# A change to a kernel

A Trainium2 kernel in Tile. Each change is traced through the code before it is run; then its result is given, and at the end why.

## The inputs

From the reference program:

~~~python
D_MODEL = 2048
BATCH = 1
SEQ = 256
DEPTH = 2
GRID_W = 64
HEAD_DIM = 128
N_HEADS = 16
N_KV = 4
GROUP = N_HEADS // N_KV
Q_WIDTH = N_HEADS * HEAD_DIM
KV_WIDTH = N_KV * HEAD_DIM
AXIS_DIM = HEAD_DIM // 2
ROPE_THETA = 10000.0
Q_BLOCK = 128
N_FOURIER_GROUPS = 4
FOURIER_GROUP_DIM = 256
F_WIDTH = N_FOURIER_GROUPS * FOURIER_GROUP_DIM
IN_WIDTH = Q_WIDTH + 2 * KV_WIDTH + F_WIDTH
N_BRANCHES = 2
MEM_TOKENS = 256
X_HEADS = 4
X_HEAD_DIM = 128
X_WIDTH = X_HEADS * X_HEAD_DIM
D_FF = 5632
CONV_WIDTH = 3
EPS = 1e-6
kernel_name = "hybrid_gqa_fourier_memxattn_convffn_encoder"
_drawn_inputs = setup_inputs
def setup_inputs(seed: int = 0) -> dict:
    key = jax.random.key(seed)
    ks = jax.random.split(key, 24)
    L = DEPTH
    def dense(k, shape, fan_in):
        return jax.random.normal(k, shape, jnp.float32) * (fan_in ** -0.5)
    def gain(k, shape):
        return 1.0 + 0.02 * jax.random.normal(k, shape, jnp.float32)
    return {
        'x': jax.random.normal(ks[0], (BATCH, SEQ, D_MODEL), jnp.float32),
        'mem': jax.random.normal(ks[1], (BATCH, MEM_TOKENS, D_MODEL), jnp.float32),
        'mix_pre_g': gain(ks[2], (L, D_MODEL)),
        'w_in': dense(ks[3], (L, D_MODEL, IN_WIDTH), D_MODEL),
        'q_norm_g': gain(ks[4], (L, HEAD_DIM)),
        'k_norm_g': gain(ks[5], (L, HEAD_DIM)),
        'w_attn_o': dense(ks[6], (L, Q_WIDTH, D_MODEL), Q_WIDTH),
        'w_four_o': dense(ks[7], (L, F_WIDTH, D_MODEL), F_WIDTH),
        'w_gate': dense(ks[8], (L, D_MODEL, N_BRANCHES * D_MODEL), D_MODEL),
        'b_gate': 0.01 * jax.random.normal(ks[9], (L, N_BRANCHES * D_MODEL), jnp.float32),
        'w_mix_o': dense(ks[10], (L, D_MODEL, D_MODEL), D_MODEL),
        'mix_post_g': gain(ks[11], (L, D_MODEL)),
        'xa_pre_g': gain(ks[12], (L, D_MODEL)),
        'mem_norm_g': gain(ks[13], (L, D_MODEL)),
        'w_xq': dense(ks[14], (L, D_MODEL, X_WIDTH), D_MODEL),
        'w_xkv': dense(ks[15], (L, D_MODEL, 2 * X_WIDTH), D_MODEL),
        'w_xo': dense(ks[16], (L, X_WIDTH, D_MODEL), X_WIDTH),
        'xa_post_g': gain(ks[17], (L, D_MODEL)),
        'ffn_pre_g': gain(ks[18], (L, D_MODEL)),
        'w_up': dense(ks[19], (L, D_MODEL, 2 * D_FF), D_MODEL),
        'conv_w': dense(ks[20], (L, CONV_WIDTH, 2 * D_FF), CONV_WIDTH),
        'conv_b': 0.01 * jax.random.normal(ks[21], (L, 2 * D_FF), jnp.float32),
        'w_down': dense(ks[22], (L, D_FF, D_MODEL), D_FF),
        'ffn_post_g': gain(ks[23], (L, D_MODEL)),
    }
def setup_inputs(seed=0):
    import zlib
    import numpy as np
    out = dict(_drawn_inputs(seed))
    spreads = {}
    factors = {'q_norm_g': 8.0,
     'k_norm_g': 8.0,
     'b_gate': 8.0,
     'mix_post_g': 2.939,
     'xa_pre_g': 3.614,
     'xa_post_g': 3.38,
     'ffn_pre_g': 2.933,
     'conv_b': 6.088,
     'ffn_post_g': 4.243}
    for name, (base, spread) in spreads.items():
        noise = np.random.default_rng([zlib.crc32(name.encode()), seed]).standard_normal(out[name].shape)
        drawn = base * np.exp(spread * noise) if base else spread * noise
        out[name] = __import__('jax').numpy.asarray(drawn.astype(out[name].dtype))
    for name, factor in factors.items():
        out[name] = (out[name] * factor).astype(out[name].dtype)
    return out
~~~

## The kernel

This version passes the check below.

~~~python
from contextlib import ExitStack
import numpy as np
import concourse.bass as bass
import concourse.tile as tile
from concourse import mybir
from concourse._compat import with_exitstack
F32 = mybir.dt.float32
F32R = mybir.dt.float32r
AF = mybir.ActivationFunctionType
ALU = mybir.AluOpType
AX = mybir.AxisListType
PSUM = bass.MemoryType.PSUM
P = 128
D = 2048
T = 256
L = 2
KT = D // P
NH = 16
NKV = 4
GRP = NH // NKV
DFF = 5632
NQ = 4
QK = DFF // P // NQ
EPS = 1e-6
UW = 2048
HW = 1024
O_MIXPRE, O_MIXPOST, O_XAPRE, O_MEMG, O_XAPOST, O_FFNPRE, O_FFNPOST = range(0, 112, 16)
O_BG, O_CW0, O_CW1, O_CW2, O_CB, O_QG, O_KG, NPAR = 112, 144, 232, 320, 408, 496, 497, 498
C_ID, C_COS, C_SIN, NCON = 0, 128, 384, 640
C_T1, C_CC, C_SC, NDFT = 0, 512, 1024, 1536
@with_exitstack
def encoder(ctx: ExitStack, tc: tile.TileContext, t, out):
    nc = tc.nc
    def pool(name, bufs=1, **kw):
        return ctx.enter_context(tc.tile_pool(name=name, bufs=bufs, **kw))
    cp = pool("const")
    big = pool("big")
    wp = pool("weights", 2)
    t1 = pool("tmp1", 5)
    t2 = pool("tmp2", 5)
    sm = pool("small", 4)
    ps_mm = pool("ps_mm", 4, space=PSUM)
    ps_sc = pool("ps_sc", 2, space=PSUM)
    ps_pt = pool("ps_pt", 1, space=PSUM)
    ps_pv = pool("ps_pv", 1, space=PSUM)
    ones = cp.tile([P, P], F32, tag="ones", name="ones")
    nc.vector.memset(ones, 1.0)
    eps_t = cp.tile([P, 1], F32, tag="eps", name="eps_t")
    nc.vector.memset(eps_t, EPS)
    zero_t = cp.tile([P, 2], F32, tag="zero", name="zero_t")
    nc.vector.memset(zero_t, 0.0)
    con = cp.tile([P, NCON], F32, tag="con", name="con")
    ident = con[:, C_ID : C_ID + P]
    cos_t = con[:, C_COS : C_COS + T]
    sin_t = con[:, C_SIN : C_SIN + T]
    pars = [cp.tile([P, NPAR], F32, tag=f"par{l}", name=f"par{l}") for l in range(L)]
    X = big.tile([P, KT, T], F32, tag="X", name="X")
    def load_x(k, n):
        nc.sync.dma_start(X[:, k : k + n], t["x"][:, k * T : (k + n) * T].rearrange("p (k n) -> p k n", k=n))
    def tmp1(name, dt=F32):
        return t1.tile([P, T], dt, tag="t1", name=name)
    def tmp2(name, dt=F32):
        return t2.tile([P, 2, T], dt, tag="t2", name=name)
    def psum(name):
        return ps_mm.tile([P, 512], F32, tag="mm", name=name)
    def psum_pv(name):
        return ps_pv.tile([P, 512], F32, tag="pv", name=name)
    def psum_pt(name):
        return ps_pt.tile([P, 512], F32, tag="pt", name=name)
    def load(src, n=UW, loads=1):
        w = wp.tile([P, UW], F32, tag="w32", name="w32")
        m = n // loads
        for c in range(0, n, m):
            nc.sync.dma_start(w[:, c : c + m], src[:, c : c + m])
        return w
    class Unit:
        def __init__(self, src, n=UW, w=None):
            self.n = n
            self.w = load(src, n) if w is None else w
            self.parts = []
        def split(self, pieces=None):
            for c in range(HW * len(self.parts), self.n, HW):
                if pieces == 0:
                    break
                pieces = pieces and pieces - 1
                m = min(HW, self.n - c)
                hi = wp.tile([P, HW], F32R, tag="whi", name="whi", bufs=4)
                nc.scalar.copy(hi[:, :m], self.w[:, c : c + m])
                lo = wp.tile([P, HW], F32R, tag="wlo", name="wlo", bufs=4)
                nc.vector.tensor_sub(lo[:, :m], self.w[:, c : c + m], hi[:, :m].bitcast(F32))
                self.parts.append((hi, lo))
        def __call__(self, col, width=P):
            hi, lo = self.parts[col // HW]
            c = col % HW
            return hi[:, c : c + width], lo[:, c : c + width]
    def unit(src, n=UW):
        w = Unit(src, n)
        w.split()
        return w
    def block(ps, w, col, a, first, last):
        hi, lo = w(col)
        nc.tensor.matmul(ps, hi, a, start=first, stop=False, skip_group_check=True)
        nc.tensor.matmul(ps[:, :T], lo, a[:, 0:T], start=False, stop=last, skip_group_check=True)
    def block_merged(ps, w, col, a, first, last):
        hi, lo = w(col)
        for i, (x, y) in enumerate(((hi, a[:, :T]), (hi, a[:, T:]), (lo, a[:, :T]))):
            nc.tensor.matmul(ps[:, :T], x, y, start=first and i == 0, stop=last and i == 2)
    def flat(a, kt):
        return a[:, kt].rearrange("p s n -> p (s n)")
    def ws_chunk(src, A, nkt, name="ws", blk=block, between=None):
        w = unit(src, nkt * P)
        ps = psum(name)
        for k in range(nkt):
            blk(ps, w, k * P, flat(A, k), k == 0, k == nkt - 1)
            if k == 8 and between is not None:
                between()
        return ps
    def ko_ws(src, A, dst):
        w = Unit(src[0])
        w.split(1)
        yield
        w.split()
        yield
        pss = [psum(f"ko{j}") for j in range(4)]
        for g in range(4):
            ahead = unit(src[g + 1]) if g < 3 else None
            yield
            for k in range(4):
                kt = 4 * g + k
                for j in range(4):
                    block_merged(pss[j], w, k * 512 + j * P, flat(A, kt), kt == 0, kt == KT - 1)
            w = ahead
            if g == 3:
                for j in range(4):
                    nc.scalar.copy(dst[j], pss[j][:, :T])
            yield
    def ko_as(src, A, pss, w0=None):
        w = Unit(src[0], w=w0)
        w.split(1)
        yield
        w.split()
        yield
        pss += [psum(f"as{j}") for j in range(2)]
        for g in range(4):
            ahead = unit(src[g + 1]) if g < 3 else None
            yield
            for k in range(4):
                kt = 4 * g + k
                hi, lo = w(k * 512, 512)
                for j in range(2):
                    ah = A[:, kt, 0, j * P : (j + 1) * P]
                    al = A[:, kt, 1, j * P : (j + 1) * P]
                    nc.tensor.matmul(pss[j], ah, hi, start=kt == 0, stop=False)
                    nc.tensor.matmul(pss[j], ah, lo, start=False, stop=False)
                    nc.tensor.matmul(pss[j], al, hi, start=False, stop=kt == KT - 1)
            w = ahead
            yield
    def run(gen):
        for _ in gen:
            pass
    def merge(ps, dst):
        b = tmp1("half")
        nc.scalar.copy(b, ps[:, T : 2 * T])
        nc.vector.tensor_add(dst, ps[:, :T], b)
    def split(src, dst):
        nc.scalar.copy(dst[:, 0], src)
        nc.vector.tensor_sub(dst[:, 1], src, dst[:, 0].bitcast(F32))
    def scaled_split(src, gain, dst):
        nc.scalar.activation(dst[:, 0], src, AF.Copy, scale=gain)
        return nc.vector.scalar_tensor_tensor(
            out=dst[:, 1], in0=src, scalar=gain, in1=dst[:, 0].bitcast(F32), op0=ALU.mult, op1=ALU.subtract
        )
    class Sums:
        def __init__(self, name, ps, ahead):
            self.acc = sm.tile([P, 2, T], F32, tag="acc", name=name, bufs=2)
            self.ps = ps
            self.ahead = ahead
            self.n = self.seen = 0
            self.waiting = []
        def add(self, src):
            pair = len(src.shape) == 3
            if self.n < 2 and not (self.n and pair):
                sq = self.acc if pair else self.acc[:, self.n]
            else:
                sq = tmp2("sq") if pair else tmp1("sq1")
            nc.scalar.activation(sq, src, AF.Square)
            if 1 < self.n < self.ahead:
                acc = self.acc if pair else self.acc[:, self.n % 2]
                nc.gpsimd.tensor_add(acc, acc, sq)
            self.n += 2 if pair else 1
            if self.n == self.ahead:
                nc.gpsimd.tensor_add(self.acc[:, 0], self.acc[:, 0], self.acc[:, 1])
                self.waiting.append((self.acc[:, 0], self.n))
            elif self.n > self.ahead:
                self.waiting += [(sq[:, 0], 1), (sq[:, 1], 1)] if pair else [(sq, 1)]
        def flush(self):
            if self.seen == 0 and self.waiting:
                nc.tensor.matmul(self.ps[:, 0:2], ones, zero_t, start=True, stop=False, skip_group_check=True)
            for a, n in self.waiting:
                self.seen += n
                for j in range(2):
                    nc.tensor.matmul(
                        self.ps[:, j : j + 1],
                        a[:, j * P : (j + 1) * P],
                        ones[:, 0:1],
                        start=False,
                        stop=self.seen == KT,
                        skip_group_check=True,
                    )
            self.waiting = []
    def rstd(ps):
        s = sm.tile([P, 2], F32, tag="std_t", name="std_t")
        root = nc.scalar.activation(s, ps[:, 0:2], AF.Sqrt, scale=1.0 / D, bias=eps_t)
        r = sm.tile([P, 2], F32, tag="rstd_t", name="rstd_t")
        nc.vector.reciprocal(r, s)
        return r, root
    def spread(r, ps):
        n = r.shape[1]
        for j in range(n):
            dg = sm.tile([P, P], F32, tag="dg", name="dg", bufs=2)
            i = nc.vector.tensor_scalar_mul(dg, ident, r[:, j : j + 1])
            nc.tensor.matmul(ps[:, j * P : (j + 1) * P], ones, dg, start=True, stop=True, skip_group_check=True)
        return i
    def rsqrt(v, name):
        shape = list(v.shape)
        r = sm.tile(shape, F32, tag=f"{name}_r", name="r", bufs=1)
        nc.scalar.activation(r, v, AF.Sqrt)
        nc.vector.reciprocal(r, r)
        a = sm.tile(shape, F32, tag=f"{name}_a", name="a", bufs=1)
        nc.vector.scalar_tensor_tensor(out=a, in0=v, scalar=-0.5, in1=r, op0=ALU.mult, op1=ALU.mult)
        nc.vector.tensor_mul(a, a, r)
        nc.vector.scalar_tensor_tensor(out=r, in0=a, scalar=1.5, in1=r, op0=ALU.add, op1=ALU.mult)
        return r
    def sqrt_ahead(src):
        j = sm.tile([P, 1], F32, tag="junk", name="junk")
        nc.scalar.activation(j, src, AF.Sqrt)
    class Pre:
        def __init__(self, sums):
            self.sums = sums
        def tokens(self, eps=False):
            self.sums.flush()
            self.t, _ = rstd(self.sums.ps)
            if eps:
                self.et = sm.tile([P, 2], F32, tag="et", name="et", bufs=2)
                nc.vector.tensor_scalar(
                    self.et, self.sums.ps[:, 0:2], EPS / D, EPS * EPS, op0=ALU.mult, op1=ALU.add
                )
        def everywhere(self):
            ps = self.sums.ps
            spread(self.t, ps[:, T:])
            self.b = sm.tile([P, T], F32, tag="rb", name="rb", bufs=1)
            nc.scalar.copy(self.b, ps[:, T:])
    def post_pre(y, ysum, gains, A, feed, fill=None):
        if fill is not None:
            next(fill)
        if feed is not None:
            next(feed)
        ysum.flush()
        ps = ysum.ps
        rt, root = rstd(ps)
        diag = spread(rt, ps[:, T:])
        if fill is not None:
            next(fill)
        if A is not None:
            sums = Sums("acc_pre", psum_pt("ps_pre"), KT)
        R = ps[:, T:]
        for k in range(0, KT, 2):
            for i in range(2 if k == 0 and A is not None else 1):
                kk = slice(i, i + 1) if k == 0 and A is not None else slice(k, k + 2)
                m = kk.stop - kk.start
                d = tmp2("dx")
                nc.vector.tensor_mul(d[:, :m], y[:, kk], R[:, None, :].to_broadcast([P, m, T]))
                on_pool = k > 0 if A is not None else k % 8 != 2 and k != 14
                (nc.gpsimd if on_pool else nc.vector).tensor_add(X[:, kk], X[:, kk], d[:, :m])
                if k == 0 and i == 0:
                    R = tmp1("rb_post")
                    nc.scalar.copy(R, ps[:, T:])
                if A is not None:
                    for c in range(kk.start, kk.stop):
                        lo = scaled_split(X[:, c], gains[c], A[:, c])
                        if c == 0 or c % 4 == 1 or c % 4 == 3:
                            with tc.issue_after(lo.ins):
                                next(feed)
            if A is not None:
                if k >= 4:
                    sums.add(X[:, k - 4 : k - 2])
                if k == 6 and fill is not None:
                    run(fill)
            else:
                nc.sync.dma_start(out[:, k * T : (k + 2) * T].rearrange("p (k n) -> p k n", k=2), X[:, k : k + 2])
        if A is not None:
            for k in (KT - 4, KT - 2):
                sums.add(X[:, k : k + 2])
        return None if A is None else Pre(sums)
    def att_scores(q, k, qs):
        sc = ps_sc.tile([P, 2, T], F32, tag="sc", name="sc")
        for j in range(2):
            nc.tensor.matmul(sc[:, j], q[:, j * P : (j + 1) * P], k, start=True, stop=True)
        mx = sm.tile([P, 2], F32, tag="mx", name="mx")
        nc.vector.tensor_reduce(mx, sc, axis=AX.X, op=ALU.max)
        nb = sm.tile([P, 2], F32, tag="nb", name="nb")
        nc.vector.scalar_tensor_tensor(out=nb, in0=mx, scalar=-1.0, in1=qs, op0=ALU.mult, op1=ALU.mult)
        e = tmp2("e")
        su = sm.tile([P, 2], F32, tag="su", name="su")
        for j in range(2):
            nc.scalar.activation(
                e[:, j], sc[:, j], AF.Exp, scale=qs[:, j : j + 1], bias=nb[:, j : j + 1], accum_out=su[:, j : j + 1]
            )
        ri = sm.tile([P, 2], F32, tag="ri", name="ri")
        nc.vector.reciprocal(ri, su)
        for j in range(2):
            nc.vector.tensor_scalar_mul(e[:, j], e[:, j], ri[:, j : j + 1])
        return e
    def att_out(h, e, v, o):
        pt = psum_pt("pt").rearrange("p (k n) -> p k n", k=2)
        for kt in range(2):
            for j in range(2):
                nc.tensor.transpose(pt[:, kt, j * P : (j + 1) * P], e[:, j, kt * P : (kt + 1) * P], ident)
        et = tmp2("et")
        nc.scalar.copy(et, pt)
        pv = psum_pv("pv")
        for kt in range(2):
            nc.tensor.matmul(pv[:, :T], v(kt), et[:, kt], start=kt == 0, stop=kt == 1)
        nc.scalar.copy(o[:, h, 0], pv[:, :T])
        nc.vector.tensor_sub(o[:, h, 1], pv[:, :T], o[:, h, 0].bitcast(F32))
    def gains_of(p_, g0):
        return [p_[:, g0 + k : g0 + k + 1] for k in range(KT)]
    def operand(name):
        return big.tile([P, KT, 2, T], F32R, tag="A", name=name)
    sqrt_ahead(eps_t)
    par = pars[0]
    nc.sync.dma_start(par[:, :O_MIXPOST], t["par"][0][:, :O_MIXPOST])
    load_x(0, 2)
    w0 = load(t["w_vu"][0, 0, 0], loads=2)
    load_x(2, 2)
    nc.sync.dma_start(par[:, O_MIXPOST:], t["par"][0][:, O_MIXPOST:])
    A = operand("A_mix")
    pss_v = []
    feed = ko_as(t["w_vu"][0, 0], A, pss_v, w0)
    gains = gains_of(par, O_MIXPRE)
    sums = Sums("acc_x", psum_pt("ps_pre"), KT)
    for k in range(KT):
        if k % 4 == 0 and k < 12:
            load_x(k + 4, 4)
        scaled_split(X[:, k], gains[k], A[:, k])
        if k == 1:
            next(feed)
            next(feed)
        if k % 2:
            sums.add(X[:, k - 1 : k + 1])
            next(feed)
    nc.sync.dma_start(con, t["con"])
    pre = Pre(sums)
    for l in range(1, L):
        nc.sync.dma_start(pars[l], t["par"][l])
    rm_b = rm_t = None
    for l in range(L):
        qkvu = big.tile([P, 32, T], F32, tag="C", name="qkvu")
        q_r, k_r = qkvu[:, 0:16], qkvu[:, 16:20]
        v_s = qkvu[:, 20:24].rearrange("p (k a) n -> p k (a n)", k=2)
        u_s = qkvu[:, 24:32].rearrange("p (k a) n -> p k (a n)", k=2)
        hb = sm.tile([P, 2 * KT], F32, tag="hb", name="hb", bufs=1)
        nc.vector.tensor_scalar_mul(hb, par[:, O_BG : O_BG + 2 * KT], 0.5)
        def token_major(pss, dst):
            for j in range(2):
                nc.scalar.activation(dst(j), pss[j], AF.Copy, scale=pre.t[:, j : j + 1])
        pss = []
        feed = ko_as(t["w_vu"][l, 1], A, pss)
        for _ in range(4):
            next(feed)
        pre.tokens(True)
        token_major(pss_v, lambda j: v_s[:, j])
        run(feed)
        token_major(pss, lambda j: u_s[:, j, 0:512])
        pss = []
        run(ko_as(t["w_vu"][l, 2], A, pss))
        pre.everywhere()
        token_major(pss, lambda j: u_s[:, j, 512:1024])
        def rope(raw, g, dst):
            x2 = tmp2("x2")
            for a, b in ((0, 32), (32, 0), (64, 96), (96, 64)):
                nc.scalar.activation(x2[a : a + 32], raw[b : b + 32], AF.Copy, scale=par[b : b + 32, g : g + 1])
            nc.vector.scalar_tensor_tensor(
                out=dst, in0=raw, scalar=par[:, g : g + 1], in1=cos_t[:, None, :].to_broadcast([P, 2, T]),
                op0=ALU.mult, op1=ALU.mult,
            )
            nc.vector.tensor_mul(x2, x2, sin_t[:, None, :].to_broadcast([P, 2, T]))
            nc.vector.tensor_add(dst, dst, x2)
        def heads(w, i, n, g, dst):
            raw = tmp2("raw")
            for j in range(2):
                merge(ws_chunk(w[j], A, KT, name="qk"), raw[:, j])
                if j == 0:
                    yield
            sq = tmp2("hsq")
            nc.scalar.activation(sq, raw, AF.Square)
            rope(raw, g, dst)
            yield
            ps = psum_pv("ps_h")
            for a in range(2):
                for j in range(2):
                    nc.tensor.matmul(
                        ps[:, 2 * a + j : 2 * a + j + 1],
                        sq[:, a, j * P : (j + 1) * P],
                        ones[:, 0:1],
                        start=True,
                        stop=True,
                    )
            nc.vector.scalar_tensor_tensor(
                out=n[:, i : i + 2],
                in0=ps[:, 0:4].rearrange("p (a j) -> p a j", a=2),
                scalar=1.0 / P,
                in1=pre.et[:, None, :].to_broadcast([P, 2, 2]),
                op0=ALU.mult,
                op1=ALU.add,
            )
        kn = sm.tile([P, NKV, 2], F32, tag="kn", name="kn", bufs=1)
        qs = sm.tile([P, NH, 2], F32, tag="qs", name="qs", bufs=1)
        pairs = [(j, kn, O_KG, k_r, 0) for j in range(0, NKV, 2)] + [(j, qs, O_QG, q_r, NKV) for j in range(0, NH, 2)]
        before = None
        for j, n, g, dst, w0 in pairs:
            this = heads([t["w_qk"][l, w0 + j + i] for i in range(2)], j, n, g, dst[:, j : j + 2])
            next(this)
            if before is not None:
                run(before)
            next(this)
            before = this
            if n is qs and j == 0:
                kn = rsqrt(kn, "kn")
            if n is qs and j in (2, 4):
                i = j - 2
                ps = psum_pt("ps_kn")
                spread(kn[:, i : i + 2].rearrange("p a j -> p (a j)"), ps)
                kk = k_r[:, i : i + 2]
                nc.vector.tensor_mul(kk, kk, ps.rearrange("p (a n) -> p a n", a=2))
        dft = wp.tile([P, UW], F32, tag="w32", name="dft")
        nc.sync.dma_start(dft[:, :NDFT], t["dft"])
        dft_s = dft[:, C_T1 : C_T1 + 2 * T].rearrange("p (k n) -> p k n", k=2)
        dft_c = dft[:, C_CC : C_CC + 2 * T].rearrange("p (k n) -> p k n", k=2)
        dft_n = dft[:, C_SC : C_SC + 2 * T].rearrange("p (k n) -> p k n", k=2)
        F = big.tile([P, 8, 2, T], F32R, tag="F", name="F")
        def tokens(g):
            ab = tmp2("ab")
            ps = psum("dft1")
            for c in range(2):
                for k in range(2):
                    nc.tensor.matmul(
                        ps[:, c * T : (c + 1) * T],
                        u_s[:, k, (2 * g + c) * P : (2 * g + c + 1) * P],
                        dft_s[:, k],
                        start=k == 0,
                        stop=k == 1,
                    )
            nc.scalar.copy(ab.rearrange("p a n -> p (a n)"), ps)
            return ab
        def channels(g, ab):
            for m in range(2):
                ps = psum("dft2")
                for lo, hi, tab2 in ((0, 129, dft_c), (129, 256, dft_n)):
                    for k in range(2):
                        nc.tensor.matmul(
                            ps[:, lo:hi],
                            tab2[:, k, m * P : (m + 1) * P],
                            ab[:, k, lo:hi],
                            start=k == 0,
                            stop=k == 1,
                        )
                even = tmp1("even")
                nc.scalar.copy(even[:, :129], ps[:, :129])
                f = tmp1("f")
                nc.vector.tensor_sub(f[:, 1:128], even[:, 1:128], ps[:, 129:256])
                nc.vector.tensor_add(f[:, 255:128:-1], even[:, 1:128], ps[:, 129:256])
                nc.vector.tensor_copy(f[:, 0:129:128], even[:, 0:129:128])
                split(f, F[:, 2 * g + m])
        ab = [tokens(0)]
        run(before)
        for g in range(1, 4):
            ab.append(tokens(g))
            channels(g - 1, ab[g - 1])
        qs = rsqrt(qs, "qs")
        nc.vector.tensor_scalar_mul(qs, qs, float(P) ** -0.5)
        channels(3, ab[3])
        O = big.tile([P, NH, 2, T], F32R, tag="B", name="O")
        e = [None] * (NH + 1)
        for h in range(NH + 1):
            if h < NH:
                e[h] = att_scores(q_r[:, h], k_r[:, h // GRP], qs[:, h])
            if h:
                j = (h - 1) // GRP
                att_out(h - 1, e[h - 1], lambda kt, j=j: v_s[:, kt, j * P : (j + 1) * P], O)
        M = big.tile([P, KT, 2, T], F32R, tag="C", name="M")
        fw = None
        for c in range(KT):
            gate = []
            for b in range(2):
                g = tmp1("gate")
                merge(ws_chunk(t["w_g"][l, 2 * c + b], A, KT, name="g"), g)
                nc.vector.tensor_mul(g, g, pre.b)
                gate.append(g)
                nc.scalar.activation(g, g, AF.Tanh, scale=0.5, bias=hb[:, b * KT + c : b * KT + c + 1])
            if c % 2 == 0:
                fw = unit(t["w_fo"][l, c // 2])
            ps = psum("f")
            for k in range(8):
                block(ps, fw, (c % 2) * 1024 + k * P, flat(F, k), k == 0, k == 7)
            f = tmp1("fo")
            merge(ps, f)
            nc.vector.scalar_tensor_tensor(out=gate[1], in0=gate[1], scalar=1.0, in1=f, op0=ALU.add, op1=ALU.mult)
            a = tmp1("ao")
            merge(ws_chunk(t["w_ao"][l, c], O, KT, name="a"), a)
            nc.vector.scalar_tensor_tensor(out=gate[0], in0=gate[0], scalar=1.0, in1=a, op0=ALU.add, op1=ALU.mult)
            nc.vector.tensor_add(gate[0], gate[0], gate[1])
            scaled_split(gate[0], 0.5, M[:, c])
        def projected(src, A_in, nkt, per, g_post, between=None):
            y = big.tile([P, KT, T], F32, tag="F", name="y")
            ysum = Sums("acc_y", psum_pv("ps_post"), KT - 4 if per > 1 else KT - 2)
            gains = gains_of(par, g_post)
            raw = None
            for c0 in range(0, KT, per):
                w = unit(src[c0 // per], per * nkt * P)
                for i in range(per):
                    c = c0 + i
                    ps = psum("y")
                    whole = per > 1 or c == KT - 1
                    for k in range(nkt):
                        (block_merged if whole else block)(
                            ps, w, (i * nkt + k) * P, flat(A_in, k), k == 0, k == nkt - 1
                        )
                        if c == KT - 1 and k == 8:
                            ysum.flush()
                    if whole:
                        ysum.add(ps[:, :T])
                        nc.vector.tensor_scalar_mul(y[:, c], ps[:, :T], gains[c])
                    else:
                        if raw is None:
                            raw = tmp2("yraw")
                        r = raw[:, c % 2]
                        merge(ps, r)
                        nc.scalar.activation(y[:, c], r, AF.Copy, scale=gains[c])
                        if c == KT - 2:
                            ysum.add(r)
                        elif c % 2:
                            ysum.add(raw)
                            raw = None
                    if c == 1:
                        sqrt_ahead(ysum.acc[:, 0, 0:1])
                    if between is not None:
                        between(c)
            return y, ysum
        MA = big.tile([P, KT, 2, T], F32R, tag="B", name="MA")
        msum = Sums("acc_m", psum_pt("ps_m"), KT) if l == 0 else None
        held = []
        def memory(c, MA, p_, msum=None):
            if c % 2 == 0:
                m = tmp2("m")
                nc.sync.dma_start(m, t["mem"][:, c * T : (c + 2) * T].rearrange("p (k n) -> p k n", k=2))
                held[:] = [m]
                if msum is not None:
                    msum.add(m)
            scaled_split(held[0][:, c % 2], p_[:, O_MEMG + c : O_MEMG + c + 1], MA[:, c])
        y, ysum = projected(t["w_mo"][l], M, KT, 1, O_MIXPOST, lambda c: memory(c, MA, par, msum))
        if l == 0:
            ps = msum.ps
            msum.flush()
            r, _ = rstd(ps)
            rm_t = cp.tile([P, 2], F32, tag="rm_t", name="rm_t")
            nc.vector.tensor_copy(rm_t, r)
            spread(rm_t, ps[:, T:])
            rm_b = cp.tile([P, T], F32, tag="rm_b", name="rm_b")
            nc.scalar.copy(rm_b, ps[:, T:])
        xb = big.tile([P, 16, T], F32, tag="C", name="xb")
        qx, kx = xb[:, 0:4], xb[:, 4:8]
        vx = xb[:, 8:12].rearrange("p (k a) n -> p k (a n)", k=2)
        def memory_key(src, MA, dst):
            w = unit(src)
            yield
            ps = psum_pt("kx")
            for k in range(KT):
                block(ps, w, k * P, flat(MA, k), k == 0, k == KT - 1)
            yield
            merge(ps, dst)
            nc.vector.tensor_mul(dst, dst, rm_b)
        A = operand("A_xa")
        feed = ko_ws(t["w_xq"][l], A, [qx[:, j] for j in range(4)])
        pre = post_pre(y, ysum, gains_of(par, O_XAPRE), A, feed, memory_key(t["w_xk"][l, 1 if l else 0], MA, kx[:, 1 if l else 0]))
        for j in range(2 if l else 1, 4):
            run(memory_key(t["w_xk"][l, j], MA, kx[:, j]))
        if l:
            nc.scalar.copy(kx[:, 0], kx_next)
        pre.tokens()
        qsx = sm.tile([P, 2], F32, tag="qsx", name="qsx")
        nc.vector.tensor_scalar_mul(qsx, pre.t, float(P) ** -0.5)
        ex = [att_scores(qx[:, h], kx[:, h], qsx) for h in range(4)]
        pss = []
        run(ko_as(t["w_xv"][l], MA, pss))
        for j in range(2):
            nc.scalar.activation(vx[:, j], pss[j], AF.Copy, scale=rm_t[:, j : j + 1])
        OX = big.tile([P, 4, 2, T], F32R, tag="A", name="OX")
        for h in range(4):
            att_out(h, ex[h], lambda kt, h=h: vx[:, kt, h * P : (h + 1) * P], OX)
        y, ysum = projected(t["w_xo"][l], OX, 4, 4, O_XAPOST)
        A = operand("A_ff")
        first = [tmp2("up0"), tmp2("up1")]
        first = [first[j // 2][:, j % 2] for j in range(4)]
        feed = ko_ws(t["w_up_ko"][l], A, first)
        pre = post_pre(y, ysum, gains_of(par, O_FFNPRE), A, feed)
        def conv(u, c, name):
            nc.vector.tensor_mul(u, u, pre.b)
            r = tmp1(name)
            nc.scalar.activation(
                r, u, AF.Identity, scale=par[:, O_CW1 + c : O_CW1 + c + 1], bias=par[:, O_CB + c : O_CB + c + 1]
            )
            nc.vector.scalar_tensor_tensor(
                out=r[:, 1:T], in0=u[:, 0 : T - 1], scalar=par[:, O_CW0 + c : O_CW0 + c + 1], in1=r[:, 1:T],
                op0=ALU.mult, op1=ALU.add,
            )
            nc.vector.scalar_tensor_tensor(
                out=r[:, 0 : T - 1], in0=u[:, 1:T], scalar=par[:, O_CW2 + c : O_CW2 + c + 1], in1=r[:, 0 : T - 1],
                op0=ALU.mult, op1=ALU.add,
            )
            return r
        NC = DFF // P
        G = [None] * NQ
        def up(c):
            qt, i = divmod(c, QK)
            if i == 0:
                G[qt] = big.tile([P, QK, 2, T], F32R, tag="C" if qt % 2 == 0 else "B", name="G")
            r = []
            for b in range(2):
                if c < 2:
                    u = first[2 * c + b]
                else:
                    u = tmp1("u")
                    ps = third[b] if c == 2 else ws_chunk(t["w_up"][l, 2 * (c - 2) + b], A, KT, name="up")
                    merge(ps, u)
                r.append(conv(u, b * NC + c, "cv"))
            nc.scalar.activation(r[0], r[0], AF.Gelu_apprx_tanh)
            nc.vector.tensor_mul(r[0], r[0], r[1])
            split(r[0], G[qt][:, i])
        third = [ws_chunk(t["w_up"][l, 0], A, KT, name="up")]
        pre.tokens()
        third.append(ws_chunk(t["w_up"][l, 1], A, KT, name="up"))
        pre.everywhere()
        MA_next = None
        AHEAD = 1
        done = 0
        y = None
        for qt in range(NQ):
            until = min(NC, (qt + 1) * QK + (AHEAD if qt + 1 < NQ else 0))
            for c in range(done, until):
                up(c)
            done = until
            if qt == 0:
                y = big.tile([P, KT, T], F32, tag="F", name="yf")
            if qt == NQ - 1:
                ysum = Sums("acc_f", psum_pv("ps_post"), KT - 2)
                gains = gains_of(par, O_FFNPOST)
            for c in range(KT):
                last = qt == NQ - 1 and c == KT - 1
                ps = ws_chunk(
                    t["w_dn"][l, qt, c], G[qt], QK, "dn", block_merged if last else block, ysum.flush if last else None
                )
                if qt == 0:
                    merge(ps, y[:, c])
                elif last:
                    nc.vector.tensor_add(y[:, c], y[:, c], ps[:, :T])
                else:
                    nc.vector.tensor_add(y[:, c], y[:, c], ps[:, :T])
                    nc.vector.tensor_add(y[:, c], y[:, c], ps[:, T:])
                if qt == NQ - 1:
                    if l + 1 < L:
                        if c == 0:
                            MA_next = big.tile([P, KT, 2, T], F32R, tag="C", name="MA_next")
                        memory(c, MA_next, pars[l + 1])
                    if c == 3:
                        sqrt_ahead(ysum.acc[:, 0, 0:1])
                    if c >= KT - 2:
                        ysum.add(y[:, c])
                        nc.scalar.activation(y[:, c], y[:, c], AF.Copy, scale=gains[c])
                    elif c % 2:
                        ysum.add(y[:, c - 1 : c + 1])
                        for i in (c - 1, c):
                            nc.scalar.activation(y[:, i], y[:, i], AF.Copy, scale=gains[i])
        if l + 1 < L:
            A = operand("A_mix")
            pss_v = []
            feed = ko_as(t["w_vu"][l + 1, 0], A, pss_v)
            kx_next = cp.tile([P, T], F32, tag="kx_next", name="kx_next")
            fill = memory_key(t["w_xk"][l + 1, 0], MA_next, kx_next)
            pre = post_pre(y, ysum, gains_of(pars[l + 1], O_MIXPRE), A, feed, fill)
            par = pars[l + 1]
        else:
            post_pre(y, ysum, None, None, None)
def _units(w, order, k0, nk):
    k, n = w.shape
    v = w.reshape(k // P, P, n // P, P)[k0 : k0 + nk]
    v = v.transpose(2, 1, 0, 3)
    if order is not None:
        v = v[order]
    return np.ascontiguousarray(v).reshape(v.shape[0], P, nk * P)
def _packed(w, nk, per):
    u = _units(w, None, 0, nk)
    return np.ascontiguousarray(u.reshape(-1, per, P, nk * P).transpose(0, 2, 1, 3)).reshape(-1, P, per * nk * P)
def _outer(w):
    k, n = w.shape
    v = w.reshape(4, 4, P, n // 512, 512).transpose(3, 0, 2, 1, 4)
    return np.ascontiguousarray(v).reshape(n // 512, 4, P, 2048)
def _cols(v):
    return np.ascontiguousarray(v.reshape(-1, P).T)
def _fm(x):
    return np.ascontiguousarray(x.T.reshape(KT, P, T).transpose(1, 0, 2)).reshape(P, KT * T)
def _constants():
    c = np.zeros((P, NCON), np.float32)
    d = np.zeros((P, NDFT), np.float32)
    c[:, C_ID : C_ID + P] = np.eye(P, dtype=np.float32)
    inv = (1.0 / (np.float32(10000.0) ** (np.arange(0, 64, 2, dtype=np.float32) / np.float32(64)))).astype(np.float32)
    tok = np.arange(T)
    pos = np.stack([tok // 64, tok % 64]).astype(np.float32)
    for half in range(2):
        ang = (inv[:, None] * pos[half][None, :]).astype(np.float32).astype(np.float64)
        for part in range(2):
            p0 = half * 64 + part * 32
            c[p0 : p0 + 32, C_COS : C_COS + T] = np.cos(ang)
            c[p0 : p0 + 32, C_SIN : C_SIN + T] = np.sin(ang) * (-1.0 if part == 0 else 1.0)
    n = np.arange(T)
    ang = 2.0 * np.pi * ((n[:, None] * n[None, :]) % T) / T
    s = np.concatenate([np.cos(ang)[:, :129], np.sin(ang)[:, 1:128]], axis=1)
    for col, m in ((C_T1, s), (C_CC, np.cos(ang) / T), (C_SC, np.sin(ang) / T)):
        d[:, col : col + 2 * T] = m.reshape(2, P, T).transpose(1, 0, 2).reshape(P, 2 * T)
    return c, d
def _layout(i):
    NC = DFF // P
    a = {"x": _fm(i["x"][0]), "mem": _fm(i["mem"][0])}
    a["con"], a["dft"] = _constants()
    par = np.zeros((L, P, NPAR), np.float32)
    st = {k: [] for k in ("w_vu", "w_qk", "w_g", "w_fo", "w_ao", "w_mo", "w_xk", "w_xv", "w_xq", "w_xo", "w_up_ko", "w_up", "w_dn")}
    pairs = [b * NC + c for c in range(NC) for b in range(2)]
    for l in range(L):
        for o, n in (
            (O_MIXPRE, "mix_pre_g"), (O_MIXPOST, "mix_post_g"), (O_XAPRE, "xa_pre_g"), (O_MEMG, "mem_norm_g"),
            (O_XAPOST, "xa_post_g"), (O_FFNPRE, "ffn_pre_g"), (O_FFNPOST, "ffn_post_g"), (O_BG, "b_gate"),
            (O_CB, "conv_b"), (O_QG, "q_norm_g"), (O_KG, "k_norm_g"),
        ):
            v = _cols(i[n][l])
            par[l, :, o : o + v.shape[1]] = v
        for j, o in enumerate((O_CW0, O_CW1, O_CW2)):
            par[l, :, o : o + 2 * NC] = _cols(i["conv_w"][l, j])
        w = i["w_in"][l]
        st["w_vu"].append(_outer(w[:, 2560:]))
        st["w_qk"].append(_units(w[:, :2560], list(range(16, 20)) + list(range(16)), 0, KT))
        st["w_g"].append(_units(i["w_gate"][l], [b * KT + c for c in range(KT) for b in range(2)], 0, KT))
        st["w_fo"].append(_packed(i["w_four_o"][l], 8, 2))
        st["w_ao"].append(_units(i["w_attn_o"][l], None, 0, KT))
        st["w_mo"].append(_units(i["w_mix_o"][l], None, 0, KT))
        st["w_xk"].append(_units(i["w_xkv"][l][:, :512], None, 0, KT))
        st["w_xv"].append(_outer(i["w_xkv"][l][:, 512:])[0])
        st["w_xq"].append(_outer(i["w_xq"][l])[0])
        st["w_xo"].append(_packed(i["w_xo"][l], 4, 4))
        w = i["w_up"][l]
        first = np.concatenate([w[:, c * P : (c + 1) * P] for c in pairs[:4]], axis=1)
        st["w_up_ko"].append(_outer(first)[0])
        st["w_up"].append(_units(w, pairs[4:], 0, KT))
        st["w_dn"].append(np.stack([_units(i["w_down"][l], None, q * QK, QK) for q in range(NQ)]))
    a["par"] = par
    for k, v in st.items():
        a[k] = np.stack(v)
    return a
def kernel(**inputs):
    import concourse.bacc as bacc
    from concourse.bass_utils import run_bass_kernel_spmd
    arrays = _layout({k: np.asarray(v) for k, v in inputs.items()})
    nc = bacc.Bacc("TRN2", target_bir_lowering=False, num_devices=1)
    t = {
        k: nc.dram_tensor(f"in_{k}", v.shape, mybir.dt.from_np(v.dtype), kind="ExternalInput").ap()
        for k, v in arrays.items()
    }
    out = nc.dram_tensor("out", (P, KT * T), F32, kind="ExternalOutput").ap()
    with tile.TileContext(nc) as tc:
        encoder(tc, t, out)
    r = run_bass_kernel_spmd(nc, [{f"in_{k}": v for k, v in arrays.items()}], core_ids=[0])
    got = r.results[0]["out"]
    return np.ascontiguousarray(got.reshape(P, KT, T).transpose(1, 0, 2).reshape(D, T).T).reshape(1, T, D)
~~~

## The check

Each version is built for the chip and then run in the instruction-level simulator with its race detector on. The run must end, and the outputs must be finite and agree with the reference within bounds. A version can fail by a data race, a semaphore race, a deadlock, NaN or inf, wrong values, a read of memory that it has not written, or a refusal by the build. The simulator fills memory that was never written with NaN and refuses most reads of bytes that still belong to an earlier tile. Tile gives a tile its slot at its first write; tiles of one tag take their slots in the order in which the code first writes them, while other ready work may be reordered; a deadlock over slots is found when the kernel is built. The race detector takes semaphore waits and drains, with what follows from them, as order. Queue order serves between TensorE's matmuls and transposes, except in the row-tile case below; on another engine it does not order a compute instruction's write after an earlier compute instruction's read, whatever the distance. It also counts as data races, when nothing orders them, two engines on one PSUM bank and 32-partition quadrant, reads included; two matmuls from different row tiles of one tiling mode into one bank and quadrant; and two Pool instructions in which different Q7 cores both read or both write the same 16 partitions, the cores being counted from each operand's start partition. A wait on an engine's compute instruction covers its earlier compute instructions. Most reads of SBUF or PSUM bytes last written under another tensor's name are refused, padding included.

## Change 1, to the kernel above

~~~diff
--- before.py
+++ after.py
@@ -53,6 +53,7 @@
     ident = con[:, C_ID : C_ID + P]
     cos_t = con[:, C_COS : C_COS + T]
     sin_t = con[:, C_SIN : C_SIN + T]
+    mk = cp.tile([P, 2, T], F32, tag="mk", name="mk")
     pars = [cp.tile([P, NPAR], F32, tag=f"par{l}", name=f"par{l}") for l in range(L)]
     X = big.tile([P, KT, T], F32, tag="X", name="X")
     def load_x(k, n):
@@ -67,27 +68,22 @@
         return ps_pv.tile([P, 512], F32, tag="pv", name=name)
     def psum_pt(name):
         return ps_pt.tile([P, 512], F32, tag="pt", name=name)
-    def load(src, n=UW, loads=1):
-        w = wp.tile([P, UW], F32, tag="w32", name="w32")
-        m = n // loads
-        for c in range(0, n, m):
-            nc.sync.dma_start(w[:, c : c + m], src[:, c : c + m])
+    def load(src, n=HW):
+        w = wp.tile([P, HW], F32, tag="w32", name="w32", bufs=6)
+        nc.sync.dma_start(w[:, :n], src)
         return w
     class Unit:
-        def __init__(self, src, n=UW, w=None):
-            self.n = n
-            self.w = load(src, n) if w is None else w
+        def __init__(self, src, n=UW):
+            self.cuts = [(c, min(HW, n - c)) for c in range(0, n, HW)]
+            self.loaded = [load(src[:, c : c + m], m) for c, m in self.cuts]
             self.parts = []
-        def split(self, pieces=None):
-            for c in range(HW * len(self.parts), self.n, HW):
-                if pieces == 0:
-                    break
-                pieces = pieces and pieces - 1
-                m = min(HW, self.n - c)
-                hi = wp.tile([P, HW], F32R, tag="whi", name="whi", bufs=4)
-                nc.scalar.copy(hi[:, :m], self.w[:, c : c + m])
-                lo = wp.tile([P, HW], F32R, tag="wlo", name="wlo", bufs=4)
-                nc.vector.tensor_sub(lo[:, :m], self.w[:, c : c + m], hi[:, :m].bitcast(F32))
+        def split(self, pieces=2):
+            i = len(self.parts)
+            for (_, m), w in list(zip(self.cuts, self.loaded))[i : i + pieces]:
+                hi = wp.tile([P, HW], F32R, tag="whi", name="whi", bufs=3)
+                nc.scalar.copy(hi[:, :m], w[:, :m])
+                lo = wp.tile([P, HW], F32R, tag="wlo", name="wlo", bufs=3)
+                nc.vector.tensor_sub(lo[:, :m], w[:, :m], hi[:, :m].bitcast(F32))
                 self.parts.append((hi, lo))
         def __call__(self, col, width=P):
             hi, lo = self.parts[col // HW]
@@ -135,7 +131,7 @@
                     nc.scalar.copy(dst[j], pss[j][:, :T])
             yield
     def ko_as(src, A, pss, w0=None):
-        w = Unit(src[0], w=w0)
+        w = w0 or Unit(src[0])
         w.split(1)
         yield
         w.split()
@@ -171,8 +167,8 @@
             out=dst[:, 1], in0=src, scalar=gain, in1=dst[:, 0].bitcast(F32), op0=ALU.mult, op1=ALU.subtract
         )
     class Sums:
-        def __init__(self, name, ps, ahead):
-            self.acc = sm.tile([P, 2, T], F32, tag="acc", name=name, bufs=2)
+        def __init__(self, name, ps, ahead, acc=None):
+            self.acc = acc if acc is not None else sm.tile([P, 2, T], F32, tag="acc", name=name, bufs=1)
             self.ps = ps
             self.ahead = ahead
             self.n = self.seen = 0
@@ -331,7 +327,7 @@
     par = pars[0]
     nc.sync.dma_start(par[:, :O_MIXPOST], t["par"][0][:, :O_MIXPOST])
     load_x(0, 2)
-    w0 = load(t["w_vu"][0, 0, 0], loads=2)
+    w0 = Unit(t["w_vu"][0, 0, 0])
     load_x(2, 2)
     nc.sync.dma_start(par[:, O_MIXPOST:], t["par"][0][:, O_MIXPOST:])
     A = operand("A_mix")
@@ -433,11 +429,10 @@
                 spread(kn[:, i : i + 2].rearrange("p a j -> p (a j)"), ps)
                 kk = k_r[:, i : i + 2]
                 nc.vector.tensor_mul(kk, kk, ps.rearrange("p (a n) -> p a n", a=2))
-        dft = wp.tile([P, UW], F32, tag="w32", name="dft")
-        nc.sync.dma_start(dft[:, :NDFT], t["dft"])
-        dft_s = dft[:, C_T1 : C_T1 + 2 * T].rearrange("p (k n) -> p k n", k=2)
-        dft_c = dft[:, C_CC : C_CC + 2 * T].rearrange("p (k n) -> p k n", k=2)
-        dft_n = dft[:, C_SC : C_SC + 2 * T].rearrange("p (k n) -> p k n", k=2)
+        dft_s, dft_t = load(t["dft"][:, C_T1:C_CC], 2 * T), load(t["dft"][:, C_CC:NDFT], 4 * T)
+        dft_s = dft_s[:, : 2 * T].rearrange("p (k n) -> p k n", k=2)
+        dft_c = dft_t[:, : 2 * T].rearrange("p (k n) -> p k n", k=2)
+        dft_n = dft_t[:, 2 * T :].rearrange("p (k n) -> p k n", k=2)
         F = big.tile([P, 8, 2, T], F32R, tag="F", name="F")
         def tokens(g):
             ab = tmp2("ab")
@@ -548,7 +543,7 @@
                         between(c)
             return y, ysum
         MA = big.tile([P, KT, 2, T], F32R, tag="B", name="MA")
-        msum = Sums("acc_m", psum_pt("ps_m"), KT) if l == 0 else None
+        msum = Sums("acc_m", psum_pt("ps_m"), KT, mk) if l == 0 else None
         held = []
         def memory(c, MA, p_, msum=None):
             if c % 2 == 0:
@@ -566,7 +561,7 @@
             rm_t = cp.tile([P, 2], F32, tag="rm_t", name="rm_t")
             nc.vector.tensor_copy(rm_t, r)
             spread(rm_t, ps[:, T:])
-            rm_b = cp.tile([P, T], F32, tag="rm_b", name="rm_b")
+            rm_b = mk[:, 0]
             nc.scalar.copy(rm_b, ps[:, T:])
         xb = big.tile([P, 16, T], F32, tag="C", name="xb")
         qx, kx = xb[:, 0:4], xb[:, 4:8]
@@ -685,7 +680,7 @@
             A = operand("A_mix")
             pss_v = []
             feed = ko_as(t["w_vu"][l + 1, 0], A, pss_v)
-            kx_next = cp.tile([P, T], F32, tag="kx_next", name="kx_next")
+            kx_next = mk[:, 1]
             fill = memory_key(t["w_xk"][l + 1, 0], MA_next, kx_next)
             pre = post_pre(y, ysum, gains_of(pars[l + 1], O_MIXPRE), A, feed, fill)
             par = pars[l + 1]
~~~

### Trace

1. The hunks, in order.
- `mk`, [P, 2, T] F32, is added to pool const.
- `load` now takes at most HW = 1024 columns from tag "w32" ([P, HW], bufs=6). `Unit` makes one load per cut. "whi" and "wlo" drop from 4 slots to 3.
- `ko_as` takes a ready `Unit` as `w0`.
- `Sums` accepts `acc`, and tag "acc" drops from 2 slots to 1.
- `w0 = Unit(...)` replaces the two-piece load at the start.
- The DFT tables become two "w32" tiles.
- `msum` accumulates in `mk`, then `rm_b = mk[:, 0]` and `kx_next = mk[:, 1]`.

2. Space, as a difference per partition. "w32" goes from 2 × 8192 = 16384 to 6 × 4096 = 24576 bytes. "whi" and "wlo" go from 16384 to 12288 each. The weights pool is 49152 bytes both before and after. `mk` adds 2048, `rm_b` and `kx_next` remove 1024 each, and "acc" loses 2048. The net is 2048 bytes less, so the growth is negative and space closes.

3. Indices of `Unit`. For n=2048 the cuts are (0,1024) and (1024,1024). For `w_dn`, n = 11·128 = 1408 gives (0,1024) and (1024,384). `split(1)` on an empty list takes [0:1]; the next `split()` takes [1:3], the one remaining part. `unit` takes [0:2]. In `__call__`, column 1280 (k=10) gives part 1, offset 256, width 128, and 384 columns were written. `ko_as` reads width 512 at columns 0, 512, 1024 and 1536, and none straddles a part. `w0 or Unit(src[0])`: `Unit` defines no `__len__` or `__bool__`, so it is truthy. Every byte read is written under its own tile.

4. Do three "whi" slots deadlock in `ko_as`? `w` holds parts p0 and p1, and `ahead = unit(src[g + 1])` wants two more before the code reaches the matmuls on `w`. The first ahead part takes slot three. The second waits for p0, whose readers are the matmuls k=0 and 1 of group g, written later in the code. Those read A[:, 4g] and A[:, 4g+1], p0 and `pss`; none reads the blocked part. At the start, `ahead` for g=1 is issued at k=1, after A[0] and A[1] are written; for g=2 at k=5, after A[4] and A[5]. The matmuls are therefore ready work that may overtake the blocked copy. They free p0, and the copy gets its slot. For g=3 there is no `ahead`. No cycle.

5. The same in `post_pre`, with `fill`. `next(fill)` splits two memory-key parts, and `next(feed)` takes the third slot with `split(1)`. The second `next(fill)` traces the matmuls that read both key parts, before `feed` wants p1 at c=0. Those need MA (complete) and the "pt" bank, whose previous tile has been read by earlier lines. At c=1 `ahead` asks for two more: one free slot, then p0 after kt=0 and 1, whose A[0] and A[1] are already traced. In `ko_ws`, p0 serves k=0 and 1 for all four `pss`; the four "mm" slots come free from `projected`'s evacuations, which precede. `issue_after(lo.ins)` only makes the Vector subtractions follow an earlier `lo`; that `lo` waits on no weight part. Closed.

6. Is `fw` held too long? At even c, `fw` has two parts: part 0 is read at once, part 1 at c+1. The "ao" unit then holds two more, making three with fw1. At c+1 the first gate unit needs two slots while fw1 stays; the "ao" matmuls free exactly two. The second gate unit follows the first one's matmuls. fw1 is then read by "f". The peak is exactly three. A strictly rotating slot choice would put a gate part on fw1's slot, but slots come from a free pool, so any released slot serves. With four slots, too, a rotating choice would have put g1 on fw1's slot and closed a cycle, which fits the free-pool reading.

7. "w32" with six slots. A `Unit` holds two until its splits. The DFT pair is held from `load` until `channels(3, ab[3])`; in between, `run(before)` only runs the norm matmuls of `heads`, without loads. Four slots stay for prefetch. `dft_t` carries columns 512 to 1535: `dft_c` is its first 512, `dft_n` its second 512, matching C_CC and C_SC. `dft_s` carries columns 0 to 511. Closed.

8. Do two "acc" tiles overlap with one slot? acc_x is flushed in `pre.tokens(True)` before acc_y is first written in `projected`. In `post_pre`, `ysum.flush()` precedes the first `sums.add`. acc_pre of the cross-attention is flushed by `pre.tokens()` before `projected(t["w_xo"]...)`. The FFN one is flushed after `third`'s first chunk, before acc_f at qt=3. The last mix one is flushed in layer 1's `pre.tokens(True)`. The one pair that did overlap, acc_m beside acc_y, is parted by `mk`. `sqrt_ahead(ysum.acc...)` also precedes the flush. No later reader remains.

9. `mk`. At n=0 with a pair, Square writes the whole of `self.acc`, so both halves are written before Pool adds to them. At n = KT Pool folds half 1 into half 0, and `msum.flush()` reads half 0 on TensorE. `nc.scalar.copy(rm_b, ps[:, T:])` overwrites half 0 only after that; Tile tracks the write after read within the one tile `mk`. Half 1 was last read by the fold. At the end of layer 0, `merge(ps, dst)` writes all of it, then it is multiplied by `rm_b`. In layer 1 `msum` is None, so nothing rewrites half 0 while keys use it, and `nc.scalar.copy(kx[:, 0], kx_next)` reads half 1 after its writer. All are SBUF operands on ACT, Vector, Pool and TensorE; bytes and name agree.

10. Weighing. No wrong index, unwritten read or overlapping lifetime was found. The riskiest new access is the fourth weight part of `ahead` in three slots; it is closed by `kt = 4 * g + k`, because the matmuls that free p0 need only A columns already written and can run before the blocked copy. The forecast is that the version passes, with a slot deadlock as the remaining risk.

Verdict before the run: it passes the check (chance of passing: 85 in 100).

### Result

The version passed the check.

## Why change 1 passed

A near version deadlocked:

~~~text
DeadlockException: Deadlock detected!
Tile acc_y_5307 (needed by I-5412, InstActivation from kernel.py::181) is waiting for a slot of tag 'acc' of pool 'small' (bufs=1); all of that tag's slots are held by acc_m_5304.
Tile sq_5691 (needed by I-5692, InstActivation from kernel.py::181) is waiting for a slot of tag 't2' of pool 'tmp2' (bufs=5); all of that tag's slots are held by m_5689, sq_5523, sq_5634, yraw_5353, yraw_5684.
Tile y_5984 (needed by I-5985, InstMatmult from kernel.py::97) is waiting for a slot of tag 'mm' of pool 'ps_mm' (bufs=4); all of that tag's slots are held by y_5762, y_5819, y_5873, y_5930.
[cut]
~~~

From that version to this one:

~~~diff
--- before.py
+++ after.py
@@ -54,4 +54,5 @@
     cos_t = con[:, C_COS : C_COS + T]
     sin_t = con[:, C_SIN : C_SIN + T]
+    mk = cp.tile([P, 2, T], F32, tag="mk", name="mk")
     pars = [cp.tile([P, NPAR], F32, tag=f"par{l}", name=f"par{l}") for l in range(L)]
     X = big.tile([P, KT, T], F32, tag="X", name="X")
@@ -167,6 +168,6 @@
         )
     class Sums:
-        def __init__(self, name, ps, ahead):
-            self.acc = sm.tile([P, 2, T], F32, tag="acc", name=name, bufs=1)
+        def __init__(self, name, ps, ahead, acc=None):
+            self.acc = acc if acc is not None else sm.tile([P, 2, T], F32, tag="acc", name=name, bufs=1)
             self.ps = ps
             self.ahead = ahead
@@ -543,5 +544,5 @@
             return y, ysum
         MA = big.tile([P, KT, 2, T], F32R, tag="B", name="MA")
-        msum = Sums("acc_m", psum_pt("ps_m"), KT) if l == 0 else None
+        msum = Sums("acc_m", psum_pt("ps_m"), KT, mk) if l == 0 else None
         held = []
         def memory(c, MA, p_, msum=None):
@@ -561,5 +562,5 @@
             nc.vector.tensor_copy(rm_t, r)
             spread(rm_t, ps[:, T:])
-            rm_b = cp.tile([P, T], F32, tag="rm_b", name="rm_b")
+            rm_b = mk[:, 0]
             nc.scalar.copy(rm_b, ps[:, T:])
         xb = big.tile([P, 16, T], F32, tag="C", name="xb")
@@ -680,5 +681,5 @@
             pss_v = []
             feed = ko_as(t["w_vu"][l + 1, 0], A, pss_v)
-            kx_next = cp.tile([P, T], F32, tag="kx_next", name="kx_next")
+            kx_next = mk[:, 1]
             fill = memory_key(t["w_xk"][l + 1, 0], MA_next, kx_next)
             pre = post_pre(y, ysum, gains_of(pars[l + 1], O_MIXPRE), A, feed, fill)
~~~

The place that could most easily have broken is the cut of tag "acc" to `bufs=1`, because two sums are alive together in layer 0. `projected` calls `between(c)` at c = 0, so `msum.add(m)` writes its accumulator before `ysum.add(raw)` writes acc_y at c = 1. The memory sum is read out only by `msum.flush()`, after `projected` has returned.

In the near version both needed the one slot: acc_y_5307 waits at I-5412 while acc_m_5304 holds it. The jam spreads from there. All five t2 slots are held by m_5689, sq_5523, sq_5634, yraw_5353 and yraw_5684, so sq_5691 (likely the Square of the next memory pair) cannot start. The four mm slots are full too. The remaining memory pairs never reach the sum, and its slot is never released.

The line that keeps this version right is `msum = Sums("acc_m", psum_pt("ps_m"), KT, mk) if l == 0 else None`, with `self.acc = acc if acc is not None else ...`: the memory sum lives in `mk`, and acc_y has the slot to itself. The original kernel was protected by `bufs=2`.

The deciding rule, that a tile holds its slot until its last read or write and a later tile of the tag waits when all of that tag's slots are held, comes from the message and Tile's slot rules. Tile rejected the near version while building, so no program of it reached a chip; the passing version on a chip is not run.

The trace in hindsight. The forecast was right. Step 8 decided it: it went through the lifetimes of the "acc" tiles and named "acc_m beside acc_y" as the only pair that overlapped, parted by `mk`. The near version's deadlock names exactly that pair.

Step 10 ranked the fourth weight part as the riskiest new access; the near run broke at the accumulator instead.

Step 7 is false where it says "The DFT pair is held from load until `channels(3, ab[3])`": only `dft_t` is, since `dft_s` is last read in `tokens(3)`. The conclusion stands.

Step 6 inferred that a freed slot serves whatever its position. The pass settles the doubts of steps 4 to 6: three "whi" and "wlo" slots build without a deadlock.

To carry over. When a tag is cut to one slot, list its tiles by first write and last read, callbacks included; two that overlap in code order need separate memory if the first one's last read depends on work stuck behind the second one's blocked write, like acc_m written inside `projected` and flushed after it.
